# Two-layer trunk: gated spatial MLP, forgetting attention, gated embedding projections

A Trainium2 kernel in Tile, and a series of changes to it. Each change is traced through the code, then its result is given.

The Python loops are fully unrolled; `split` turns an fp32 operand into a high and a low float32r part, and `mm3` forms a product from three matmuls on the tensor engine. In the first layer the passes over `g` handle two channel groups each: `seven_products` builds the u and z halves from products in PSUM banks 0 to 3, `spatial_weights` and `gate_spatial` use banks 4 to 7, and `done` applies the activation. Apart from those of `x_dma`, loads go through the sync engine's queue by `dma`, weights are staged in `RAW` (some at `o_X` in `R1`) and split into `W` by `prefetch`, and per-group spatial data alternates between two sets chosen by `z = g % 2`. The framework derives read-after-write, write-after-read and write-after-write dependencies from the program order and places the semaphores. `queued` adds scheduling edges from the instructions held in `behind` to what its block issues on the same engines.

## The inputs

The reference program's inputs, by name, type and shape:

~~~text
x_prompt: float32 [1, 512, 1024]
x_sample: float32 [8, 16, 1024]
cache_fox_k: float32 [1, 8, 256, 16, 128]
cache_fox_v: float32 [1, 8, 256, 16, 128]
cache_fox_logf: float32 [1, 8, 256, 16]
p_prompt: float32 [2, 1, 512, 256]
p_sample: float32 [2, 8, 16, 256]
norm_pre: float32 [2, 1024]
norm_post: float32 [2, 1024]
gmlp_w_in: float32 [1, 1024, 6144]
gmlp_ln_g: float32 [1, 2048]
gmlp_ln_b: float32 [1, 2048]
gmlp_w_s: float32 [1, 16, 128, 128]
gmlp_b_s: float32 [1, 16, 128]
gmlp_w_out: float32 [1, 2048, 1024]
fox_w_in: float32 [1, 1024, 8208]
fox_b_f: float32 [1, 16]
fox_w_out: float32 [1, 2048, 1024]
ple_w_proj: float32 [2, 256, 1024]
ple_w_gate: float32 [2, 1024, 1024]
~~~

## The kernel

This version passes the check below. Parts that the changes do not touch are left out, as marked.

~~~python
from contextlib import ExitStack, contextmanager
import numpy as np
import concourse.bass as bass
from concourse import mybir
F32 = mybir.dt.float32
F32R = mybir.dt.float32r
AF = mybir.ActivationFunctionType
ALU = mybir.AluOpType
PSUM = bass.MemoryType.PSUM
DRAM = bass.MemoryType.DRAM
P = 128
D = 1024
E = 2048
H = 16
DH = 128
SEQ = 512
NB = 8
TS = 16
PAST = 256
NT = 5
TOK = NT * P
SA = 384
RMS_EPS = 1e-6
LN_EPS = 1e-5
BIG = 1e30
C_ID, C_BLK, C_CM, C_SEL, C_TRI, C_T16, C_M16, C_N = 0, 128, 256, 384, 640, 1152, 1168, 1184
def shape_constants():
    c = np.zeros((P, C_N), np.float32)
# ... lines 29 to 38 left out
def hybrid_trunk(tc, x_prompt, x_sample, ck, cv, clf, p_prompt, p_sample, norm_pre, norm_post,
                 g_win, ln_g, ln_b, w_s, b_s, g_wout, f_win, b_f, f_wout, w_proj, w_gate, consts,
                 y_p, y_s, st_v, fk_p, fv_p, fl_p, fk_s, fv_s, fl_s):
    nc = tc.nc
    NRAW, NW = 3, 5
    N_SMALL = 312
    N_R1 = 17664
    N_WARM = 3
    sbuf = tc.alloc_tile_pool(name="sbuf", bufs=1)
    psum = tc.alloc_tile_pool(name="psum", bufs=1, space=PSUM)
    dram = tc.alloc_tile_pool(name="dram", bufs=1, space=DRAM)
    W = sbuf.tile([P, NW * 2048], F32R, name="W")
    WF = sbuf.tile([P, 256], F32R, name="WF")
    A = sbuf.tile([P, 10240], F32R, name="A")
    RAW = sbuf.tile([P, NRAW * 1024], F32, name="RAW")
    CST = sbuf.tile([P, C_N], F32, name="CST")
    SML = sbuf.tile([P, N_SMALL], F32, name="SML")
    R1 = sbuf.tile([P, N_R1], F32, name="R1")
    def second(name, dt):
        pool = tc.alloc_tile_pool(name=name, bufs=1, reuse_waits="tile")
        return pool, pool.tile([P, 10240], dt, name=name + "_t")
    PB = [psum.tile([P, 512], F32, name=f"pb{i}") for i in range(8)]
    x_sc = dram.tile([NT, P, D], F32, name="x_sc")
    y_sc = dram.tile([H, P, TOK], F32, name="y_sc")
    c_sc = dram.tile([H, SEQ], F32, name="c_sc")
    cs_sc = dram.tile([P, 272], F32, name="cs_sc")
    rs_sc = dram.tile([16, P], F32, name="rs_sc")
    def r1(o, n, p=P):
        return R1[:p, o:o + n]
    def f(ap):
        return ap.bitcast(F32)
    counters = {}
    def ring(name, lst):
        i = counters.get(name, 0)
        counters[name] = i + 1
        return lst[i % len(lst)]
    def bank(lst=(0, 1, 2, 3, 4, 5, 6, 7)):
        return PB[ring(("bank", lst), lst)]
    def small(n=1, keep=False):
        name, first, end = ("kept", 0, 172) if keep else ("small", 172, N_SMALL)
        i = counters.get(name, first)
        if i + n > end:
            assert not keep
            i = first
        counters[name] = i + n
        return SML[:, i:i + n]
    behind = {}
    def dma(out, in_):
        behind["sp"] = nc.sync.dma_start(out=out, in_=in_)
    @contextmanager
    def queued(*engines):
        with ExitStack() as stack:
            for e in engines:
                stack.enter_context(tc.issue_after(behind[e].ins))
            yield
    units = []
    def u_rows(w, r0, c0, k, n):
        units.append((w[r0:r0 + k * P, c0:c0 + n].rearrange("(k p) n -> p k n", p=P), k))
# ... lines 97 to 103 left out
    def u_tail(wout, layer):
        for h in range(2):
            for kk in range(8):
                u_rows(wout[0], kk * 256, h * 512, 2, 512)
        for h in range(2):
            u_rows(w_proj[layer], 0, h * 512, 2, 512)
        for h in range(2):
            for kk in range(4):
                u_rows(w_gate[layer], kk * 256, h * 512, 2, 512)
    u_tail(g_wout, 0)
    for p in range(8):
        for part in (2, 1, 0, 3):
            for kk in range(2):
                u_rows(f_win[0], kk * 512, part * E + p * 256, 4, 256)
    u_tail(f_wout, 1)
    S0, S1 = 16, 48
    SEVEN = (0, 2)
    items = []
    for i in range(len(units)):
        if not S0 <= i < S1 or i % 4 - i % 2 not in SEVEN:
            items.append((i, None))
        elif i % 2 == 0:
            items += [(i, j) for j in range(4)]
    n0 = S1 + 16 + 2 + 8
    few = range(n0, n0 + 64 + 12)
    place, last_use = [], [-1] * (2 * NW)
    state = {"raw": 0, "used": 0}
    def raw_of(i):
        if S0 <= i < S1:
            z = (i - S0 + 1) % 4
            if z == NRAW:
                return r1(o_X, 1024)
        else:
            z = i % NRAW if i < S0 else (i + 1) % NRAW
        return RAW[:, z * 1024:z * 1024 + 1024]
    def fetch(upto):
        while state["raw"] < min(upto, len(units)):
            ap, k = units[state["raw"]]
            dma(raw_of(state["raw"]).rearrange("p (k n) -> p k n", k=k), ap)
            state["raw"] += 1
    def left_operands(i, j):
        (a11, a21), (a12, a22) = ([raw_of(r).rearrange("p (k n) -> p k n", k=4)[:, :, z:z + P] for z in (0, P)] for r in (i, i + 1))
        s2, s3, s1, s4 = (SF[:, z * 512:z * 512 + 512].rearrange("p (k n) -> p k n", k=4) for z in range(4))
        if j == 0:
            for o, a, b, op in ((s1, a21, a22, ALU.add), (s2, s1, a11, ALU.subtract), (s3, a11, a21, ALU.subtract),
                                (s4, a12, s2, ALU.subtract)):
                nc.gpsimd.tensor_tensor(out=o, in0=a, in1=b, op=op)
        return (a11, SF[:, :1024], SF[:, 1024:2048], raw_of(i + 1))[j]
    def prefetch(upto, i0=0):
        while len(place) < min(upto, len(items)):
            i = len(place)
            u, j = items[i]
            taken = {z for k in range(i0, i) for z in place[k]}
            step = 1 if j == 0 else 2
            free = [z for z in range(0, 2 * (NW - (u in few)), step) if not taken & set(range(z, z + step))]
            if not free:
                return
            z = min(free, key=lambda z: max(last_use[z:z + step]))
            place.append(range(z, z + step))
            last_use[z:z + step] = [i] * step
            fetch(u + 1 if j is None else u + 2)
            o, n = z * 1024, step * 512
            hi, lo = W[:, o:o + n], W[:, o + n:o + 2 * n]
            if j is None:
                split(hi, lo, raw_of(u))
            else:
                split(*((x.rearrange("p (k n) -> p k n", k=4) for x in (hi, lo)) if j == 0 else (hi, lo)), left_operands(u, j))
                if u > S0:
                    fetch(u + 4)
    def weights(n):
        i0 = state["used"]
        state["used"] += n
        prefetch(i0 + 2 * NW, i0)
        res = []
        for i in range(i0, i0 + n):
            u, j = items[i]
            k, o, m = units[u][1], place[i][0] * 1024, len(place[i]) * 512
            if j in (1, 2):
                views = [W[:, o + z:o + z + m].rearrange("p (a k n) -> p k a n", a=2, k=k) for z in (0, m)]
            else:
                views = [W[:, o + z:o + z + m].rearrange("p (k n) -> p k n", k=k) for z in (0, m)]
            res.append(tuple(views))
        return res
    def seven_left():
        for j in range(4):
            (w,) = weights(1)
            for a in range(1 if j == 0 else 2):
                yield tuple(z[:, :, a] if j in (1, 2) else z[:, :, a * P:(a + 1) * P] for z in w)
    def mm3(out, lhs, rhs, start, stop):
        (lh, ll), (rh, rl) = lhs, rhs
        nc.tensor.matmul(out, lh, rh, start=start, stop=False)
        nc.tensor.matmul(out, lh, rl, start=False, stop=False)
        nc.tensor.matmul(out, ll, rh, start=False, stop=stop)
    ident = CST[:, C_ID:C_ID + P]
    blk = CST[:, C_BLK:C_BLK + P]
    causal = CST[:, C_CM:C_CM + P]
    tri = CST[:, C_TRI:C_TRI + 512]
    mhalf = small(keep=True)
    nc.vector.memset(mhalf, -0.5)
    def split(hi, lo, src):
        nc.scalar.activation(out=hi, in_=src, func=AF.Copy)
        nc.vector.tensor_tensor(out=lo, in0=src, in1=f(hi), op=ALU.subtract)
    def rstd_of(ss, eps, mean=False, keep=False):
        t = small()
        if mean:
            nc.vector.tensor_scalar(out=t, in0=ss, scalar1=eps, scalar2=None, op0=ALU.add)
        else:
            nc.vector.tensor_scalar(out=t, in0=ss, scalar1=1.0 / D, scalar2=eps, op0=ALU.mult, op1=ALU.add)
        q = small(keep=keep)
        nc.gpsimd.tensor_tensor(out=q, in0=t, in1=mhalf, op=ALU.pow)
        return q
    def tok_rows(prompt, sample, t):
        return prompt[t * P:(t + 1) * P] if t < 4 else sample
    xin_p, xin_s = x_prompt[0], x_sample.rearrange("b q d -> (b q) d")
    yo_p, yo_s = y_p[0], y_s.rearrange("b q d -> (b q) d")
    def transposed_split(src, hi_of, lo_of, banks):
        for c in range(2):
            b = bank(banks)
            for j in range(4):
                nc.tensor.transpose(out=b[:, j * P:(j + 1) * P], in_=src[:, (4 * c + j) * P:(4 * c + j + 1) * P], identity=ident)
            bv = b.rearrange("p (k n) -> p k n", k=4)
            split(hi_of(c), lo_of(c), bv)
    def norm_to_hT(x, junk, xn, gpre, t, banks):
        ss = small()
        nc.scalar.activation(out=junk, in_=x, func=AF.Square, accum_out=ss)
        rs = rstd_of(ss, RMS_EPS)
        nc.vector.scalar_tensor_tensor(out=xn, in0=x, scalar=rs, in1=gpre, op0=ALU.mult, op1=ALU.mult)
        transposed_split(xn, lambda c: h_hi[:, 4 * c:4 * c + 4, t * P:(t + 1) * P],
                         lambda c: h_lo[:, 4 * c:4 * c + 4, t * P:(t + 1) * P], banks)
    h_hi, h_lo = (A[:, z:z + 5120].rearrange("p (k n) -> p k n", k=8) for z in (0, 5120))
    def h_at(k, a, b):
        return h_hi[:, k, a:b], h_lo[:, k, a:b]
    SPLITS = ((0, SA), (SA, TOK))
    def channel_steps(ws, hh, banks, splits=SPLITS):
        out = [bank(banks), bank(banks)]
        for k in range(8):
            w = [z[:, k % 4, hh * P:(hh + 1) * P] for z in ws[k // 4]]
            for (a, b), o in zip(splits, out):
                mm3(o[:, :b - a], w, h_at(k, a, b), k == 0, k == 7)
            yield 0.9
        return out
    def run(steps):
        while True:
            try:
                next(steps)
            except StopIteration as e:
                return e.value
    def channel_unit(ws, hh, banks):
        return run(channel_steps(ws, hh, banks, ((0, TOK // 2), (TOK // 2, TOK))))
    def interleave(steps, pieces):
        now, todo = 0.0, sorted(pieces, key=lambda x: x[0])
        for took in steps:
            now += took
            while todo and todo[0][0] <= now:
                todo.pop(0)[1]()
        for _, piece in todo:
            piece()
    pool2, R2 = second("r2a", F32)
    def r2(o, n, p=P):
        return R2[:p, o:o + n]
    def x_dma(eng, t, h):
        eng.dma_start(out=r2(t * D + h * 512, 512), in_=tok_rows(xin_p, xin_s, t)[:, h * 512:(h + 1) * 512])
# ... lines 266 to 284 left out
    for t in range(NT):
# ... lines 286 to 290 left out
        sq = small()
        nc.vector.tensor_tensor(out=sq, in0=ss[0], in1=ss[1], op=ALU.add)
        rs = rstd_of(sq, RMS_EPS)
        for h in range(2):
# ... lines 295 to 300 left out
    HT = TOK // 2
    pool2.release()
    pool2 = tc.alloc_tile_pool(name="r2t", bufs=1, reuse_waits="tile")
    TB = pool2.tile([P, 7680], F32R, name="tb")
    SF = pool2.tile([P, 2560], F32, name="sf")
    def quarter(i, j):
        return tuple(z[:, 4 * i:4 * i + 4, j * HT:(j + 1) * HT] for z in (h_hi, h_lo))
    def right_sum(i):
        return tuple(TB[:, z:z + 4 * HT].rearrange("p (k n) -> p k n", k=4) for z in (i * 2560, i * 2560 + 1280))
    b11, b12, b21, b22, t_a, t_b = (r1(10240 + z * 1280, 1280).rearrange("p (k n) -> p k n", k=4) for z in (0, 1, 2, 3, 4, 0))
    def right_operands():
        for q, (i, j) in zip((b11, b12, b21, b22), ((0, 0), (0, 1), (1, 0), (1, 1))):
            hi, lo = quarter(i, j)
            nc.vector.tensor_tensor(out=q, in0=f(hi), in1=f(lo), op=ALU.add)
        for o, a, b, dst in ((t_a, b12, b11, 0), (t_b, b22, t_a, 1), (b21, b21, t_b, 2), (b12, b22, b12, None)):
            nc.vector.tensor_tensor(out=o, in0=a, in1=b, op=ALU.subtract)
            if dst is not None:
                split(*right_sum(dst), o)
    def v_at(p, t):
        return r1(p * 2560 + t * 512, 512)
    lng, lnb = small(16, keep=True), small(16, keep=True)
    def spatial_constants():
# ... lines 323 to 325 left out
        dma(gb[16:32], ln_b[0].rearrange("(g c) -> g c", c=P))
        dma(wa, w_s[0].rearrange("g i j -> i g j"))
        nc.vector.tensor_reduce(out=sums[0:64], in_=wa[0:64, :, 0:64], op=ALU.add, axis=mybir.AxisListType.X)
        nc.vector.tensor_reduce(out=sums[64:128], in_=wa[64:128], op=ALU.add, axis=mybir.AxisListType.X)
        b = bank()
        nc.tensor.transpose(out=b[:, :32], in_=gb[:32], identity=ident[:32, :32])
# ... lines 332 to 334 left out
        nc.scalar.activation(out=rows, in_=b[:16, 32:160], func=AF.Copy)
        dma(rs_sc, rows)
    stats = [small(24, keep=True) for _ in range(NT)]
    for p in range(4):
        if p == 2:
            with queued("act", "dve", "sp"):
                spatial_constants()
        out = [bank((0, 1, 2, 3, 4, 5, 6, 7)) for _ in range(NT)]
        for kk in range(4):
            (w,) = weights(1)
            for t in range(NT):
                for j in range(2):
                    k = 2 * kk + j
                    mm3(out[t], h_at(k, t * P, (t + 1) * P), (w[0][:, j], w[1][:, j]), k == 0, k == 7)
            if (p, kk) == (1, 1):
                with queued("act", "dve"):
                    right_operands()
            if (p, kk) == (3, 1):
                split(*quarter(0, 1), b12)
        for t in range(NT):
            behind["act"] = nc.scalar.activation(out=v_at(p, t), in_=out[t], func=AF.Gelu_apprx_tanh)
            behind["dve"] = nc.vector.bn_stats(out=stats[t][:, 6 * p:6 * p + 6], in_=v_at(p, t))
    def load_ln(p):
        dma(r1(o_ln, 512), ln_g[0, p * 512:(p + 1) * 512].partition_broadcast(P))
        dma(r1(o_ln + 512, 512), ln_b[0, p * 512:(p + 1) * 512].partition_broadcast(P))
    with queued("sp"):
        load_ln(0)
    fetch(S0 + 4)
    mu, rs, shift = [], [], []
    for t in range(NT):
        mv = small(2, keep=True)
        nc.vector.bn_aggr(out=mv, in_=stats[t].rearrange("p (a b) -> p a b", b=6))
        mu.append(mv[:, 0:1])
        rs.append(rstd_of(mv[:, 1:2], LN_EPS, mean=True, keep=True))
        if t < 4:
            shift.append(small(keep=True))
            nc.vector.scalar_tensor_tensor(out=shift[t], in0=mv[:, 0:1], scalar=-1.0, in1=rs[t], op0=ALU.mult, op1=ALU.mult)
    def layer_norm_panel(p):
        for t in range(4):
            nc.scalar.activation(out=v_at(p, t), in_=v_at(p, t), func=AF.Identity, scale=rs[t], bias=shift[t])
        v = v_at(p, 4)
        nc.vector.scalar_tensor_tensor(out=v, in0=v, scalar=mu[4], in1=r1(o_ln, 512), op0=ALU.subtract, op1=ALU.mult)
        nc.vector.scalar_tensor_tensor(out=v, in0=v, scalar=rs[4], in1=r1(o_ln + 512, 512), op0=ALU.mult, op1=ALU.add)
        dma(st_v[0].rearrange("b q e -> (b q) e")[:, p * 512:(p + 1) * 512], v)
        if p < 3:
            load_ln(p + 1)
    T = 10240
    o_u, o_tz = T, T + 1280
    o_wsr, o_wm, o_ws, o_bs, o_ax, o_A = (T + 2560 + z for z in (0, 256, 512, 768, 1024, 1152))
    w16 = r1(o_A, 256).rearrange("p (g j) -> p g j", g=16)
    assert o_A + 256 <= o_X
    for b in range(NB):
        dma(w16[b * TS:(b + 1) * TS], w_s[0, :, :TS, :TS].rearrange("g i j -> i g j"))
    for z in range(2):
        nc.gpsimd.memset(r1(o_wm + z * P, P)[64:128, 0:64], 0.0)
    SPA = (4, 5, 6, 7)
    spb = SF[:, 2048 + HT:2048 + HT + P], r1(o_th + HT, P)
    def spatial_weights(g):
        z = g % 2
        raw, wm, ws, ax = r1(o_wsr + z * P, P), r1(o_wm + z * P, P), r1(o_ws + z * P, P), r1(o_ax, P)
        dma(raw, w_s[0, g])
        dma(r1(o_bs + z * P, P), b_s[0, g].partition_broadcast(P))
        dma(spb[z], rs_sc[g].partition_broadcast(P))
        nc.vector.scalar_tensor_tensor(out=spb[z], in0=spb[z], scalar=lnb[:, g:g + 1], in1=r1(o_bs + z * P, P), op0=ALU.mult, op1=ALU.add)
        nc.vector.tensor_tensor(
            out=ax.rearrange("p (b j) -> p b j", b=NB), in0=blk.rearrange("p (b j) -> p b j", b=NB),
            in1=w16[:, g:g + 1, :].broadcast_to([P, NB, TS]), op=ALU.mult)
        b = bank(SPA)
        nc.tensor.transpose(out=b[:, :P], in_=raw, identity=ident)
        nc.tensor.transpose(out=b[:, P:2 * P], in_=ax, identity=ident)
        nc.scalar.activation(out=wm[0:64, :], in_=b[0:64, 0:P], func=AF.Copy)
        nc.scalar.activation(out=wm[64:128, 64:128], in_=b[64:128, 64:P], func=AF.Copy)
        nc.scalar.activation(out=ws, in_=b[:, P:2 * P], func=AF.Copy)
    def uv_of(g):
        return r1(o_u + (g % 2) * TOK, TOK), r1(o_tz + (g % 2) * TOK, TOK)
    def y0_at(g):
        return r1(g // 4 * 2560, 2560).rearrange("p (t n) -> p t n", t=NT)[:, :, (g % 4) * P:(g % 4 + 1) * P]
    m1, u2, u3 = (r1(o_sum + z * HT, HT) for z in range(3))
    HALF = (slice(0, HT), slice(HT, TOK))
    UZ = (0, 1, 2, 3)
    def seven_products(into, done):
        rights = (quarter(0, 0), right_sum(1), quarter(0, 1), right_sum(0), quarter(1, 1), quarter(1, 0), right_sum(2))
        def total(i, j, a, b):
            nc.vector.tensor_tensor(out=into(i, j), in0=a, in1=b, op=ALU.add)
            done(i, j, into(i, j))
        for n, (w, right) in enumerate(zip(seven_left(), rights)):
            o = bank(UZ)[:, :HT]
            for k in range(4):
                mm3(o, (w[0][:, k], w[1][:, k]), (right[0][:, k], right[1][:, k]), k == 0, k == 3)
            if n == 0:
                nc.scalar.activation(out=m1, in_=o, func=AF.Copy)
            elif n == 1:
                nc.vector.tensor_tensor(out=u2, in0=m1, in1=o, op=ALU.add)
            elif n == 2:
                nc.vector.tensor_tensor(out=u3, in0=u2, in1=o, op=ALU.add)
            elif n == 3:
                total(1, 1, u3, o)
                nc.vector.tensor_tensor(out=u2, in0=u2, in1=o, op=ALU.add)
            elif n == 4:
                total(0, 1, u2, o)
            elif n == 5:
                total(0, 0, m1, o)
            else:
                total(1, 0, u3, o)
    def eight_products(done):
        wz = weights(2)
        for i in range(2):
            for j, o in enumerate(channel_unit(wz, i, UZ)):
                done(i, j, o[:, :HT])
    def gate_spatial(g):
        u, tz = uv_of(g)
        nc.vector.scalar_tensor_tensor(out=tz, in0=tz, scalar=0.5, in1=u, op0=ALU.mult, op1=ALU.mult)
        z = g % 2
        wm, ws, bs = r1(o_wm + z * P, P), r1(o_ws + z * P, P), r1(o_bs + z * P, P)
        b0, b1 = bank(SPA), bank(SPA)
        pnl, c0 = g // 4, (g % 4) * P
        for t in range(4):
            nc.tensor.matmul(b0[:, t * P:(t + 1) * P], v_at(pnl, t)[:, c0:c0 + P], wm, start=True, stop=True)
        nc.tensor.matmul(b1[:, :P], v_at(pnl, 4)[:, c0:c0 + P], ws, start=True, stop=True)
        y = y0_at(g)
        nc.vector.scalar_tensor_tensor(out=y[:, :4], in0=b0.rearrange("p (t i) -> p t i", t=4), scalar=lng[:, g:g + 1],
                                       in1=spb[z].unsqueeze(1).broadcast_to([P, 4, P]), op0=ALU.mult, op1=ALU.add)
        nc.vector.tensor_tensor(
            out=y[:, 4].rearrange("p (t i) -> p t i", t=NB), in0=b1[:, :P].rearrange("p (t i) -> p t i", t=NB),
            in1=bs[:, :TS].unsqueeze(1).broadcast_to([P, NB, TS]), op=ALU.add)
        nc.vector.tensor_tensor(out=y, in0=y, in1=tz.rearrange("p (t i) -> p t i", t=NT), op=ALU.mult)
        if g + 2 < 16:
            spatial_weights(g + 2)
    def finish_u(g, i, j, c):
        nc.scalar.activation(out=uv_of(g + i)[0][:, HALF[j]], in_=c, func=AF.Gelu_apprx_tanh)
    def finish_z(g, i, j, c):
        th = (r1(o_th, HT), SF[:, 2048:2048 + HT])[j]
        behind["act"] = nc.scalar.activation(out=th, in_=c, func=AF.Tanh, scale=0.5)
        behind["dve"] = nc.vector.scalar_tensor_tensor(out=uv_of(g + i)[1][:, HALF[j]], in0=th, scalar=1.0, in1=c, op0=ALU.add, op1=ALU.mult)
    layer_norm_panel(0)
    spatial_weights(0)
    spatial_weights(1)
    for g in range(0, 16, 2):
        for part, finish in ((0, finish_u), (1, finish_z)):
            if 2 * part in SEVEN:
                seven_products(lambda i, j: uv_of(g + i)[part][:, HALF[j]], lambda i, j, c: finish(g, i, j, c))
            else:
                eight_products(lambda i, j, c: finish(g, i, j, c))
        if g < 6:
            with queued("act", "dve"):
                layer_norm_panel(1 + g // 2)
        for i in range(2):
            gate_spatial(g + i)
    def tail(layer, y_at, first_banks, attention=None):
        nonlocal pool2
        last = layer == 1
        x1 = [r1(t * D, D) for t in range(NT)]
        pp = [r1(5120 + t * D, D) for t in range(NT)]
        o0 = [r1(10240 + t * 512, 512) for t in range(NT)]
        o_xn, o_tmp, o_tg = 10240, 13824, 14848
        gpost, gpre = r1(12800, D), r1(15872, D)
        pr = [r1(14848 + t * 256, 256) for t in range(NT)]
        pT = [A[:, z:z + 2 * TOK].rearrange("p (k n) -> p k n", k=2) for z in (7680, 7680 + 2 * TOK)]
        psf = p_sample[layer].rearrange("b q d -> (b q) d")
        def embedding_input(banks):
            for t in range(NT):
                dma(pr[t], tok_rows(p_prompt[layer, 0], psf, t))
            dma(gpost, norm_post[layer].partition_broadcast(P))
            for t in range(NT):
                b = bank(banks)
                for k in range(2):
                    nc.tensor.transpose(out=b[:, k * P:(k + 1) * P], in_=pr[t][:, k * P:(k + 1) * P], identity=ident)
                bv = b[:, :256].rearrange("p (k n) -> p k n", k=2)
                split(pT[0][:, :, t * P:(t + 1) * P], pT[1][:, :, t * P:(t + 1) * P], bv)
        if not last:
            embedding_input((5, 6, 7))
        def y_part(i, z):
            o = (i // 2) % 3 * 2560 + (i % 2) * 1280 + z * TOK
            return A[:, o:o + TOK]
        ready = 0
        def split_y(upto):
            nonlocal ready
            while ready < min(upto, 32):
                y, parts = y_at(ready % 16, ready // 16), (y_part(ready, 0), y_part(ready, 1))
                split(*(parts if last else (x.rearrange("p (t n) -> p t n", t=NT) for x in parts)), y)
                ready += 1
        ss = []
        halves = (first_banks, (5, 6, 7, 0, 1))
        def out_steps(h, kks):
            out = [PB[i] for i in halves[h]]
            for kk in kks:
                (w,) = weights(1)
                split_y(min(2 * kk + 4, 14) if attention and h == 0 and kk < 7 else 16 * h + 2 * kk + 6)
                if h == 1 and kk == 2 and last:
                    embedding_input((2, 3, 4))
                if h == 1 and kk == 5:
                    for t in range(NT):
                        dma(x1[t], tok_rows(xin_p, xin_s, t) if not last else x_sc[t])
                for t in range(NT):
                    for j in range(2):
                        g = 2 * kk + j
                        i, ts = 16 * h + g, slice(t * P, (t + 1) * P)
                        mm3(out[t], (y_part(i, 0)[:, ts], y_part(i, 1)[:, ts]), (w[0][:, j], w[1][:, j]), g == 0, g == 15)
                    yield 1.36
        for h in range(2):
            out = [PB[i] for i in halves[h]]
            if h == 0 and attention:
                interleave(out_steps(0, range(7)), attention)
                run(out_steps(0, (7,)))
            else:
                run(out_steps(h, range(8)))
            if h == 0:
                for t in range(NT):
                    nc.scalar.activation(out=o0[t], in_=out[t], func=AF.Copy)
                    s = small()
                    junk = r1(o_tmp, 512) if not last else o_junk
                    nc.scalar.activation(out=junk, in_=o0[t], func=AF.Square, accum_out=s)
                    ss.append(s)
        pw = weights(2)
        def embed(t):
            for h in range(2):
                b = PB[4]
                for k in range(2):
                    mm3(b, (pT[0][:, k, t * P:(t + 1) * P], pT[1][:, k, t * P:(t + 1) * P]), (pw[h][0][:, k], pw[h][1][:, k]), k == 0, k == 1)
                nc.scalar.activation(out=pp[t][:, h * 512:(h + 1) * 512], in_=b, func=AF.Copy)
        pool2.release()
        pool2, X = second("r2x", F32R) if not last else second("r2z", F32R)
        x1T = [[X[:, t * 2048 + z:t * 2048 + z + D].rearrange("p (k n) -> p k n", k=8) for z in (0, D)] for t in range(NT)]
        for t in range(NT):
            o1 = out[t]
            tm = r1(o_tmp + (t % 2) * 512, 512)
            s1 = small()
            nc.scalar.activation(out=tm, in_=o1, func=AF.Square, accum_out=s1)
            s = small()
            nc.vector.tensor_tensor(out=s, in0=s1, in1=ss[t], op=ALU.add)
            rs = rstd_of(s, RMS_EPS)
            nc.vector.scalar_tensor_tensor(out=tm, in0=o1, scalar=rs, in1=gpost[:, 512:], op0=ALU.mult, op1=ALU.mult)
            nc.vector.scalar_tensor_tensor(out=o0[t], in0=o0[t], scalar=rs, in1=gpost[:, :512], op0=ALU.mult, op1=ALU.mult)
            nc.vector.tensor_tensor(out=x1[t][:, :512], in0=x1[t][:, :512], in1=o0[t], op=ALU.add)
            nc.vector.tensor_tensor(out=x1[t][:, 512:], in0=x1[t][:, 512:], in1=tm, op=ALU.add)
            transposed_split(x1[t], lambda c: x1T[t][0][:, 4 * c:4 * c + 4], lambda c: x1T[t][1][:, 4 * c:4 * c + 4], (2, 3))
        for t in range(NT):
            embed(t)
        if not last:
            dma(gpre, norm_pre[1].partition_broadcast(P))
        for h in range(2):
            gw = weights(4)
            for t in range(NT):
                b = bank((0, 1, 2, 3, 4))
# ... lines 579 to 582 left out
                nc.scalar.activation(out=tg, in_=b, func=AF.Tanh, scale=0.5)
                nc.vector.scalar_tensor_tensor(out=tg, in0=tg, scalar=1.0, in1=pp[t][:, cs], op0=ALU.add, op1=ALU.mult)
                nc.vector.scalar_tensor_tensor(out=x1[t][:, cs], in0=tg, scalar=0.5, in1=x1[t][:, cs], op0=ALU.mult, op1=ALU.add)
                if last:
                    dma(tok_rows(yo_p, yo_s, t)[:, cs], x1[t][:, cs])
# ... lines 588 to 592 left out
    PRJ, ATT = (0, 1, 2, 3), (4, 5, 6)
    RA, RC, RD = 0, 15424, 10240
# ... lines 595 to 597 left out
    def tmpa(n, p=P):
        nonlocal o
        res = r2(o, n, p)
        o += n
        return res
# ... lines 603 to 606 left out
    bfb = tmpa(H)
    dma(bfb, b_f[0].partition_broadcast(P))
    cc = tmpa(256).rearrange("p (t b h) -> p t b h", t=2, b=NB)
    for t in range(2):
# ... lines 611 to 622 left out
    def forget_logits():
        for (a, b) in SPLITS:
            pb = bank(ATT)
            for k in range(8):
                hi, lo = h_at(k, a, b)
                if k == 0:
                    nc.tensor.matmul(pb[:32, :b - a], wf[:, k], hi, start=True, stop=False)
                nc.tensor.matmul(pb[:H, :b - a], wf[:, k, :H], lo, start=False, stop=False)
                if k > 0:
                    nc.tensor.matmul(pb[:32, :b - a], wf[:, k], hi, start=False, stop=(k == 7))
            nc.scalar.activation(out=fT[:, a:b], in_=pb[:32, :b - a], func=AF.Copy)
    def log_forget():
# ... lines 635 to 637 left out
        nc.vector.tensor_copy(out=ft, in_=pb[:, :NT * 32].rearrange("p (t c h) -> p t c h", t=NT, c=2))
        nc.vector.tensor_tensor(out=fx3, in0=ft[:, :, 0], in1=ft[:, :, 1], op=ALU.add)
        nc.vector.tensor_tensor(out=fx3, in0=fx3, in1=bfb.unsqueeze(1).broadcast_to([P, NT, H]), op=ALU.add)
        nc.vector.scalar_tensor_tensor(out=fa, in0=fx, scalar=-1.0, in1=fx, op0=ALU.mult, op1=ALU.max)
        nc.scalar.activation(out=fe, in_=fa, func=AF.Exp, scale=-1.0)
        nc.vector.tensor_scalar(out=fu, in0=fe, scalar1=1.0, scalar2=None, op0=ALU.add)
        nc.scalar.activation(out=fl, in_=fu, func=AF.Ln)
        nc.vector.scalar_tensor_tensor(out=fe, in0=fu, scalar=-1.0, in1=fe, op0=ALU.add, op1=ALU.subtract)
        nc.vector.reciprocal(out=fu, in_=fu)
        nc.vector.tensor_tensor(out=fe, in0=fe, in1=fu, op=ALU.mult)
        nc.vector.tensor_tensor(out=fl, in0=fl, in1=fe, op=ALU.subtract)
        nc.vector.scalar_tensor_tensor(out=lft, in0=fx, scalar=0.0, in1=fl, op0=ALU.min, op1=ALU.subtract)
        dma(fl_p[0, 0].rearrange("(t p) h -> p t h", p=P), lf3[:, :4])
        dma(fl_s[0].rearrange("b q h -> (b q) h"), lf3[:, 4])
# ... lines 652 to 668 left out
    def v_of(p):
        return r1(RA + (p % 2) * 4608, 1280).rearrange("p (t n) -> p t n", t=NT)
    def q_of(h):
        return r1(RA + ((h // 2) % 2) * 4608 + 1280 + (h % 2) * 512, 512)
    def k_of(h):
        return r1(RA + ((h // 2) % 2) * 4608 + 2304 + (h % 2) * 512, 512)
    def z_of(h):
        return r1(RA + ((h // 2) % 2) * 4608 + 3328 + (h % 2) * TOK, TOK)
    def qpad(h):
        return r1(RA + 9216 + ((h // 2) % 2) * 512 + (h % 2) * 256, 256).rearrange("p (b h q) -> p b h q", b=NB, h=2)
# ... lines 679 to 684 left out
    def kn_of(h):
        return r1(o_kn + ((h // 2) % 2) * 256 + (h % 2) * P, P)
    nc.gpsimd.memset(r1(RA + 9216, 1024), 0.0)
    fv_rows = lambda p, t: (fv_p[0, 0, t * P:(t + 1) * P, 2 * p:2 * p + 2, :] if t < 4
                            else fv_s[0, :, :, 2 * p:2 * p + 2, :].rearrange("b q h d -> (b q) h d"))
    def project_v(p):
        v = v_of(p)
        ws = weights(2)
        for t in range(NT):
            b = bank(PRJ)
            for k in range(8):
                w = ws[k // 4]
                mm3(b[:, :256], h_at(k, t * P, (t + 1) * P), (w[0][:, k % 4], w[1][:, k % 4]), k == 0, k == 7)
                if k % 2:
                    yield 0.72
            nc.scalar.activation(out=v[:, t], in_=b[:, :256], func=AF.Copy)
            dma(fv_rows(p, t), v[:, t].rearrange("p (h d) -> p h d", h=2))
    def project_k(p):
        ws = weights(2)
        for hh in range(2):
            h = 2 * p + hh
            a, b = yield from channel_steps(ws, hh, PRJ)
            kt, kn = k_of(h), kn_of(h)
            nc.scalar.activation(out=kt[:, :SA], in_=a[:, :SA], func=AF.Copy)
# ... lines 709 to 717 left out
    def project_q(p):
        ws = weights(2)
        for hh in range(2):
            h = 2 * p + hh
            a, b = yield from channel_steps(ws, hh, PRJ)
            q, qp = q_of(h), qpad(h)
            nc.scalar.activation(out=q[:, :SA], in_=a[:, :SA], func=AF.Copy, scale=scale)
            nc.scalar.activation(out=q[:, SA:], in_=b[:, :P], func=AF.Copy, scale=scale)
            nc.vector.tensor_scalar(out=qp[:, :, hh, :], in0=b[:, P:2 * P].rearrange("p (b q) -> p b q", b=NB),
                                    scalar1=scale, scalar2=None, op0=ALU.mult)
    def project_z(p):
        ws = weights(2)
        for hh in range(2):
            tz = z_of(2 * p + hh)
            banks = yield from channel_steps(ws, hh, PRJ)
            for (a, b), ps in zip(SPLITS, banks):
                nc.scalar.activation(out=tz[:, a:b], in_=ps[:, :b - a], func=AF.Tanh, scale=0.5)
                nc.vector.scalar_tensor_tensor(out=tz[:, a:b], in0=tz[:, a:b], scalar=1.0, in1=ps[:, :b - a], op0=ALU.add, op1=ALU.mult)
    def project(p, parts):
        for part in parts:
            yield from part(p)
    def y_of(h):
        return r1(o_y0 if h % 2 == 0 else o_y1, TOK)
    def prompt_pieces(h):
        p, hh = h // 2, h % 2
# ... lines 743 to 746 left out
        O = PB[7]
        prs, pts = {}, {}
        def load():
            dma(w0, c_sc[h].partition_broadcast(P))
        def setup():
            split(kh, kl, k)
            split(qh, ql, q)
            nc.vector.tensor_tensor(
                out=w1.rearrange("p (t j) -> p t j", t=4), in0=w0.rearrange("p (t j) -> p t j", t=4),
                in1=causal.unsqueeze(1).broadcast_to([P, 4, P]), op=ALU.add)
        def scores(i):
            n = (i + 1) * P
            d = slice(i * P, n)
            S = bank(ATT)
            if i:
                mm3(S[:, :n], (qh[:, d], ql[:, d]), (kh[:, :n], kl[:, :n]), True, True)
            else:
                nc.tensor.matmul(S[:, :n], q[:, d], k[:, :n], start=True, stop=True)
            pr = prs[i] = ring("P", (r2(o_P, 512), r2(o_P + 512, 512), r1(o_P2, 512)))
            m = small()
            init = -3e38
            if i:
                m0 = small()
                nc.vector.tensor_tensor_reduce(out=pr[:, :i * P], in0=S[:, :i * P], in1=w0[:, :i * P], scale=1.0, scalar=init,
                                               op0=ALU.subtract, op1=ALU.max, accum_out=m0)
                init = m0
            nc.vector.tensor_tensor_reduce(out=pr[:, d], in0=S[:, d], in1=w1[:, d], scale=1.0, scalar=init,
                                           op0=ALU.subtract, op1=ALU.max, accum_out=m)
            nm, sm = small(), small()
            nc.vector.tensor_scalar(out=nm, in0=m, scalar1=-1.0, scalar2=None, op0=ALU.mult)
# ... lines 777 to 780 left out
        def turn(i):
            n, pr = (i + 1) * P, prs[i]
            tb = bank(ATT)
            for j in range(i + 1):
                nc.tensor.transpose(out=tb[:, j * P:(j + 1) * P], in_=pr[:, j * P:(j + 1) * P], identity=ident)
            pt = pts[i] = r1(o_PT + ring("PT", (0, 1)) * 512, 512)
            nc.scalar.activation(out=pt[:, :n], in_=tb[:, :n], func=AF.Copy)
        def values(i):
            d, pt = slice(i * P, (i + 1) * P), pts[i]
            for j in range(i + 1):
                nc.tensor.matmul(O[:, d], v[:, j, hh * P:(hh + 1) * P], pt[:, j * P:(j + 1) * P], start=(j == 0), stop=(j == i))
            if i == 3:
                nc.vector.scalar_tensor_tensor(out=y_of(h)[:, :512], in0=O, scalar=0.5, in1=z_of(h)[:, :512], op0=ALU.mult, op1=ALU.mult)
        return load, setup, scores, turn, values
    def kv_of(p, bg):
        i = 2 * p + bg
        kr = r2(o_K, 2048).rearrange("p (h b n) -> p h b n", h=2, b=4)
        kt = r2(o_KT, 2176).rearrange("p (h b k) -> p h b k", h=2, b=4)
        vv = [r2(o_V + (2 * i + z) % 3 * 1024, 1024).rearrange("p (b t n) -> p b t n", b=2, t=2) for z in range(2)]
        return kr, kt, vv
    def load_k(p, bg):
        kr, _, _ = kv_of(p, bg)
        for hh in range(2):
            for qd in range(4):
                d = slice(qd * 32, (qd + 1) * 32)
                dma(kr[d, hh].rearrange("p b (c d) -> p (b c) d", d=32),
                    ck[0, 4 * bg:4 * bg + 4, :, 2 * p + hh, d].rearrange("b (c j) d -> j (b c) d", j=32))
    def load_v(p, bg):
        for z, vv in enumerate(kv_of(p, bg)[2]):
            b = 4 * bg + 2 * z
            dma(vv.rearrange("p b t n -> p (b t) n"), cv[0, b:b + 2, :, 2 * p:2 * p + 2, :].rearrange("b (t k) h d -> k (b t) (h d)", k=P))
    def turn_k(p, bg):
        kr, kt, _ = kv_of(p, bg)
        for hh in range(2):
            for bl in range(4):
                nc.vector.transpose(out=kt[:, hh, bl, :PAST], in_=kr[:, hh, bl])
            nc.gpsimd.tensor_copy(out=kt[:, hh, :, PAST:], in_=kn_of(2 * p + hh)[:, 64 * bg:64 * bg + 64].rearrange("p (b k) -> p b k", b=4))
    def sample_pieces(p, bg):
# ... lines 819 to 825 left out
        def masks():
            dma(Wc, cs_sc[16 * p + 8 * bg:16 * p + 8 * bg + 8].unsqueeze(1).broadcast_to([8, TS, 272]))
            nc.gpsimd.tensor_tensor(out=Wc[:, PAST:], in0=Wc[:, PAST:], in1=CST[:, C_M16:C_M16 + TS], op=ALU.add)
        def scores():
            S = bank(ATT)
# ... lines 831 to 846 left out
        def turn():
            tb = bank(ATT)
            for j, o_ in enumerate((0, P, 272)):
                nc.tensor.transpose(out=tb[:, j * P:(j + 1) * P], in_=pr[:, o_:o_ + P], identity=ident)
            nc.scalar.activation(out=pt, in_=tb[:, :384], func=AF.Copy)
        def values():
            O = bank(ATT)
            nc.tensor.matmul(O[:, :256], pt[:, 256:], v_of(p)[:, 4], start=True, stop=False)
            for t in range(2):
                for bl in range(4):
                    nc.tensor.matmul(O[32 * bl:32 * bl + 32, :256], pt[:, t * P + 32 * bl:t * P + 32 * bl + 32],
                                     vv[bl // 2][:, bl % 2, t], start=False, stop=(t == 1))
            nc.scalar.activation(out=os_, in_=O[:, :256], func=AF.Copy, scale=kept["ri"])
# ... lines 860 to 871 left out
    def prompt_times(h, t0, step):
        load, setup, scores, turn, values = prompt_pieces(h)
        res = [(t0 - 12, load), (t0 - step + 0.1, setup)]
        for i in range(4):
            for after, f in ((0, scores), (7.5, turn), (12.5, values)):
                res.append((t0 + step * i + after, lambda f=f, i=i: f(i)))
        return res
    def sample_times(p, bg, t0):
        masks, scores, turn, values, gate = sample_pieces(p, bg)
        return [(t0 - 10, masks), (t0, scores), (t0 + 7.5, turn), (t0 + 12.5, values), (t0 + 17.5, gate)]
    def kv_times(p, bg, t0):
        return [(t0 - 2, lambda: load_v(p, bg)), (t0 - 4, lambda: turn_k(p, bg))]
    def store_y(p):
        for hh in range(2):
            dma(y_sc[2 * p + hh], y_of(2 * p + hh))
    def y_again(g, half):
        if g >= 14:
            return y_of(g)
        if half == 0 and 7 <= g < 11:
            return f(A[:, 7680 + (g - 7) * TOK:7680 + (g - 6) * TOK])
        return r1(g * TOK, TOK) if g < 7 else r2((g - 7) * TOK, TOK)
    def load_y(heads, half):
        for g in heads:
            dma(y_again(g, half), y_sc[g])
    PARTS = (project_v, project_k, project_q, project_z)
# ... lines 897 to 913 left out
    ATT = (5, 6)
# ... lines 915 to 920 left out
_INS = ['x_prompt', 'x_sample', 'cache_fox_k', 'cache_fox_v', 'cache_fox_logf', 'p_prompt', 'p_sample', 'norm_pre', 'norm_post',
        'gmlp_w_in', 'gmlp_ln_g', 'gmlp_ln_b', 'gmlp_w_s', 'gmlp_b_s', 'gmlp_w_out', 'fox_w_in', 'fox_b_f', 'fox_w_out',
        'ple_w_proj', 'ple_w_gate']
_OUTS = [(1, 512, 1024), (8, 16, 1024), (1, 8, 16, 2048), (1, 1, 512, 16, 128), (1, 1, 512, 16, 128), (1, 1, 512, 16),
         (1, 8, 16, 16, 128), (1, 8, 16, 16, 128), (1, 8, 16, 16)]
def kernel(**inputs):
# ... lines 927 to 934 left out
    for name, a in arrays.items():
        args.append(nc.dram_tensor(name, a.shape, mybir.dt.from_np(a.dtype), kind="ExternalInput").ap())
    for i, shape in enumerate(_OUTS):
        args.append(nc.dram_tensor(f"out_{i}", shape, F32, kind="ExternalOutput").ap())
# ... lines 939 to 943 left out
~~~

## The check

Each version is built for the chip and then run in the instruction-level simulator with its race detector on. The run must end, and the outputs must be finite and agree with the reference within bounds. A version can fail by a data race (a PSUM bank conflict among them), a semaphore race, a deadlock, NaN or inf, wrong values, a read of memory that it has not written, or a refusal by the build. The simulator fills memory that was never written with NaN and refuses most reads of bytes that still belong to an earlier tile. Tile gives a tile its slot at its first write; tiles of one tag take their slots in the order in which the code first writes them, while other ready work may be reordered; a deadlock over slots is found when the kernel is built.

## Change 1, to the kernel above

This one passes the check and is taken as given; a later change starts from it.

~~~diff
--- before.py
+++ after.py
@@ -415,7 +415,7 @@
     def seven_products(into, done):
         rights = (quarter(0, 0), right_sum(1), quarter(0, 1), right_sum(0), quarter(1, 1), quarter(1, 0), right_sum(2))
         def total(i, j, a, b):
-            nc.vector.tensor_tensor(out=into(i, j), in0=a, in1=b, op=ALU.add)
+            behind["dve"] = nc.vector.tensor_tensor(out=into(i, j), in0=a, in1=b, op=ALU.add)
             done(i, j, into(i, j))
         for n, (w, right) in enumerate(zip(seven_left(), rights)):
             o = bank(UZ)[:, :HT]
~~~

## Change 2, to the kernel above

~~~diff
--- before.py
+++ after.py
@@ -389,6 +389,11 @@
         nc.gpsimd.memset(r1(o_wm + z * P, P)[64:128, 0:64], 0.0)
     SPA = (4, 5, 6, 7)
     spb = SF[:, 2048 + HT:2048 + HT + P], r1(o_th + HT, P)
+    def spatial_loads(g):
+        z = g % 2
+        dma(r1(o_wsr + z * P, P), w_s[0, g])
+        dma(r1(o_bs + z * P, P), b_s[0, g].partition_broadcast(P))
+        dma(spb[z], rs_sc[g].partition_broadcast(P))
     def spatial_weights(g):
         z = g % 2
         raw, wm, ws, ax = r1(o_wsr + z * P, P), r1(o_wm + z * P, P), r1(o_ws + z * P, P), r1(o_ax, P)
@@ -467,14 +472,18 @@
         behind["act"] = nc.scalar.activation(out=th, in_=c, func=AF.Tanh, scale=0.5)
         behind["dve"] = nc.vector.scalar_tensor_tensor(out=uv_of(g + i)[1][:, HALF[j]], in0=th, scalar=1.0, in1=c, op0=ALU.add, op1=ALU.mult)
     layer_norm_panel(0)
-    spatial_weights(0)
-    spatial_weights(1)
+    spatial_loads(0)
+    spatial_loads(1)
     for g in range(0, 16, 2):
         for part, finish in ((0, finish_u), (1, finish_z)):
             if 2 * part in SEVEN:
                 seven_products(lambda i, j: uv_of(g + i)[part][:, HALF[j]], lambda i, j, c: finish(g, i, j, c))
             else:
                 eight_products(lambda i, j, c: finish(g, i, j, c))
+            if part == 0:
+                with queued("act", "dve"):
+                    spatial_weights(g)
+                    spatial_weights(g + 1)
         if g < 6:
             with queued("act", "dve"):
                 layer_norm_panel(1 + g // 2)
~~~

The change adds `spatial_loads`, calls it for 0 and 1 before the loop in place of `spatial_weights`, and calls `spatial_weights` for both groups after part 0, queued. Two things are to be checked: whether `spb[z]` is freshly loaded from `rs_sc` before every scaling by `lnb`, and whether the queued calls complete `wm`, `ws` and `bs` for `g` before `gate_spatial(g)` reads them, without a scheduling cycle.

Every `spatial_weights` call still begins with its three loads, among them `dma(spb[z], rs_sc[g].partition_broadcast(P))`, and only then scales `spb[z]` in place by `lnb[:, g:g + 1]`. There are 30 calls: 16 in the new block and 14 from `gate_spatial`, so groups 2 to 15 are prepared twice. Each scaling has its own load in front of it, and the tracked write-after-write and read-after-write dependencies keep that order. No scaled value is scaled again; `spatial_loads(0)` and `spatial_loads(1)` only write the same rows earlier.

With `z = g % 2`, the block fills set 0 for `g` and set 1 for `g + 1`. `gate_spatial(g)` follows in program order, reads `wm`, `ws` and `bs`, and calls `spatial_weights(g + 2)` only after those reads.

At the block, `behind` holds the last Gelu and `bn_stats` of the v panels in the first pass, and the previous pass's `finish_z` instructions afterwards. Both stand earlier in program order, as does the source of every data dependency. All edges point forward, so no cycle exists.

Verdict: it passes the check.

Result: the version passed the check.

## Change 3, on top of change 2

~~~diff
--- before.py
+++ after.py
@@ -397,9 +397,6 @@
     def spatial_weights(g):
         z = g % 2
         raw, wm, ws, ax = r1(o_wsr + z * P, P), r1(o_wm + z * P, P), r1(o_ws + z * P, P), r1(o_ax, P)
-        dma(raw, w_s[0, g])
-        dma(r1(o_bs + z * P, P), b_s[0, g].partition_broadcast(P))
-        dma(spb[z], rs_sc[g].partition_broadcast(P))
         nc.vector.scalar_tensor_tensor(out=spb[z], in0=spb[z], scalar=lnb[:, g:g + 1], in1=r1(o_bs + z * P, P), op0=ALU.mult, op1=ALU.add)
         nc.vector.tensor_tensor(
             out=ax.rearrange("p (b j) -> p b j", b=NB), in0=blk.rearrange("p (b j) -> p b j", b=NB),
@@ -464,9 +461,9 @@
             in1=bs[:, :TS].unsqueeze(1).broadcast_to([P, NB, TS]), op=ALU.add)
         nc.vector.tensor_tensor(out=y, in0=y, in1=tz.rearrange("p (t i) -> p t i", t=NT), op=ALU.mult)
         if g + 2 < 16:
-            spatial_weights(g + 2)
+            spatial_loads(g + 2)
     def finish_u(g, i, j, c):
-        nc.scalar.activation(out=uv_of(g + i)[0][:, HALF[j]], in_=c, func=AF.Gelu_apprx_tanh)
+        behind["act"] = nc.scalar.activation(out=uv_of(g + i)[0][:, HALF[j]], in_=c, func=AF.Gelu_apprx_tanh)
     def finish_z(g, i, j, c):
         th = (r1(o_th, HT), SF[:, 2048:2048 + HT])[j]
         behind["act"] = nc.scalar.activation(out=th, in_=c, func=AF.Tanh, scale=0.5)
~~~

The change removes the three loads from `spatial_weights`, makes `gate_spatial` call `spatial_loads(g + 2)`, and records the activation of `finish_u` in `behind["act"]`. Two things are to be checked: whether each group's `raw`, `bs` and `spb[z]` are loaded once and `spb[z]` scaled once before `gate_spatial` reads them, and whether the loads for `g + 2` overwrite those buffers only after group `g` has finished with them.

`spatial_loads` is called twice before the loop and, under `if g + 2 < 16:`, 14 times from `gate_spatial`: 16 calls, one per group. `spatial_weights` is now called only after part 0, for `g` and `g + 1` in eight passes: also 16. The loads of a group stand before its scaling in program order, and the read-after-write dependency makes the scaling wait for them. `spb[z]` is therefore `rs_sc[g]` times `lnb` plus `bs`, once. `th` ends at `SF` column 2367 and `spb[0]` begins at 2368, so `finish_z` leaves it alone.

Group `g` uses `raw` in its transpose, and `bs` and `spb[z]` last in `gate_spatial(g)`. `spatial_loads(g + 2)` is the closing statement there, after those reads, and `g + 1` has the other set. The write-after-read wait is taken before the loads are dispatched: the Trainium skill's page "DMA: Bandwidth & Descriptors" puts such waits on the issuing sequencer.

The newly recorded Gelu of `finish_u` precedes the block, so the queue edges also point forward.

Verdict: it passes the check.

Result: the version passed the check.

## Change 4, on top of change 1

~~~diff
--- before.py
+++ after.py
@@ -1,3 +1,4 @@
+import itertools
 from contextlib import ExitStack, contextmanager
 import numpy as np
 import concourse.bass as bass
@@ -143,10 +144,10 @@
             state["raw"] += 1
     def left_operands(i, j):
         (a11, a21), (a12, a22) = ([raw_of(r).rearrange("p (k n) -> p k n", k=4)[:, :, z:z + P] for z in (0, P)] for r in (i, i + 1))
-        s2, s3, s1, s4 = (SF[:, z * 512:z * 512 + 512].rearrange("p (k n) -> p k n", k=4) for z in range(4))
+        s1, s4, s2, s3 = (SF[:, z * 512:z * 512 + 512].rearrange("p (k n) -> p k n", k=4) for z in range(4))
         if j == 0:
-            for o, a, b, op in ((s1, a21, a22, ALU.add), (s2, s1, a11, ALU.subtract), (s3, a11, a21, ALU.subtract),
-                                (s4, a12, s2, ALU.subtract)):
+            for o, a, b, op in ((s1, a21, a22, ALU.add), (s2, s1, a11, ALU.subtract), (s4, a12, s2, ALU.subtract),
+                                (s3, a11, a21, ALU.subtract)):
                 nc.gpsimd.tensor_tensor(out=o, in0=a, in1=b, op=op)
         return (a11, SF[:, :1024], SF[:, 1024:2048], raw_of(i + 1))[j]
     def prefetch(upto, i0=0):
@@ -185,10 +186,13 @@
             res.append(tuple(views))
         return res
     def seven_left():
-        for j in range(4):
-            (w,) = weights(1)
-            for a in range(1 if j == 0 else 2):
-                yield tuple(z[:, :, a] if j in (1, 2) else z[:, :, a * P:(a + 1) * P] for z in w)
+        (w,) = weights(1)
+        yield tuple(z[:, :, :P] for z in w)
+        for a, w in itertools.product(range(2), weights(2)):
+            yield tuple(z[:, :, a] for z in w)
+        (w,) = weights(1)
+        for a in range(2):
+            yield tuple(z[:, :, a * P:(a + 1) * P] for z in w)
     def mm3(out, lhs, rhs, start, stop):
         (lh, ll), (rh, rl) = lhs, rhs
         nc.tensor.matmul(out, lh, rh, start=start, stop=False)
@@ -392,9 +396,6 @@
     def spatial_weights(g):
         z = g % 2
         raw, wm, ws, ax = r1(o_wsr + z * P, P), r1(o_wm + z * P, P), r1(o_ws + z * P, P), r1(o_ax, P)
-        dma(raw, w_s[0, g])
-        dma(r1(o_bs + z * P, P), b_s[0, g].partition_broadcast(P))
-        dma(spb[z], rs_sc[g].partition_broadcast(P))
         nc.vector.scalar_tensor_tensor(out=spb[z], in0=spb[z], scalar=lnb[:, g:g + 1], in1=r1(o_bs + z * P, P), op0=ALU.mult, op1=ALU.add)
         nc.vector.tensor_tensor(
             out=ax.rearrange("p (b j) -> p b j", b=NB), in0=blk.rearrange("p (b j) -> p b j", b=NB),
~~~

The change reorders the sums in `SF`, makes `seven_left` take two weight items at once and alternate between them, and removes the three loads from `spatial_weights`. Two things are to be checked: whether each left operand that `seven_left` yields meets its partner in `rights` and its branch on `n`, and whether `raw`, `bs` and `spb[z]` hold group `g`'s data when `spatial_weights(g)` reads them.

`SF` now holds s1, s4 in columns 0 to 1023 and s2, s3 in 1024 to 2047. `itertools.product(range(2), weights(2))` turns the items fastest, so `seven_left` yields a11, s1, s2, s4, s3, a12, a22. `rights` and the branches on `n` still expect a11, s2, s3, s1, s4, a12, a22: s1 meets `right_sum(1)`, s2 `quarter(0, 1)`, s4 `right_sum(0)` and s3 `quarter(1, 1)`. That fault yields finite wrong sums, which only a comparison after the run can show.

`spatial_weights(0)` is called before the loop, and its three loads are gone. Its first instruction scales in place with `in0=spb[z]`, and `spb[0]` is `SF` columns 2368 to 2495. `left_operands` writes columns 0 to 2047 and `finish_z` 2048 to 2367; the removed load from `rs_sc` was what filled `spb[0]`. `raw` and `bs`, at `R1` columns 12800 and 13568, lie inside `b21` (12800 to 14079), which `right_operands` wrote, so they hold stale data. The scaling's `spb[0]` operand is unwritten, and this read stops the run before any outputs are compared.

Verdict: it reads memory that it has not written, or goes out of bounds.

Result: the version read memory that it had not written, or went out of bounds.

~~~text
RuntimeError: Attempt to read data for sbuf tensor sf_223 (id: 15) accessed memory that's uninitialized
~~~

## Change 5, to the kernel above

~~~diff
--- before.py
+++ after.py
@@ -475,6 +475,10 @@
                 seven_products(lambda i, j: uv_of(g + i)[part][:, HALF[j]], lambda i, j, c: finish(g, i, j, c))
             else:
                 eight_products(lambda i, j, c: finish(g, i, j, c))
+            if part == 0:
+                with queued("act", "dve"):
+                    spatial_weights(g)
+                    spatial_weights(g + 1)
         if g < 6:
             with queued("act", "dve"):
                 layer_norm_panel(1 + g // 2)
~~~

The change calls `spatial_weights(g)` and `spatial_weights(g + 1)` after part 0 of each loop pass, queued behind `act` and `dve`, and keeps the existing calls. Two things are to be checked: whether a repeated call reloads `spb[z]` before scaling it by `lnb` again, and whether the rewritten `wm`, `ws` and `bs` hold group `g`'s values when `gate_spatial(g)` reads them.

The loads remain inside `spatial_weights`, so each call issues `dma(spb[z], rs_sc[g].partition_broadcast(P))` before the in-place scaling. The calls run 0, 1, 0, 1, 2, 3, 2, 3 and so on: 2 before the loop, 16 in the new block, 14 from `gate_spatial`, 32 in all. A repeated call's load overwrites the value that the first call scaled, and the scaling waits for that load by read-after-write. Each result is `rs_sc[g]` times `lnb` plus `bs`, with one factor.

The repeat also reloads `raw` from `w_s[0, g]` and `bs` from `b_s[0, g]`, and recomputes `ax` from `w16`, so `wm` and `ws` receive group `g`'s values again. The copies into `wm` skip the block that `memset` zeroed. Part 1 then writes z in `R1` columns 11520 to 12799, below `o_wsr` at 12800. `gate_spatial(g)` reads set `g % 2` before its own `spatial_weights(g + 2)` overwrites it. The instructions in `behind` all precede the block, so its edges point forward like the data dependencies.

Verdict: it passes the check.

Result: the version passed the check.

## Change 6, on top of change 2

~~~diff
--- before.py
+++ after.py
@@ -397,9 +397,6 @@
     def spatial_weights(g):
         z = g % 2
         raw, wm, ws, ax = r1(o_wsr + z * P, P), r1(o_wm + z * P, P), r1(o_ws + z * P, P), r1(o_ax, P)
-        dma(raw, w_s[0, g])
-        dma(r1(o_bs + z * P, P), b_s[0, g].partition_broadcast(P))
-        dma(spb[z], rs_sc[g].partition_broadcast(P))
         nc.vector.scalar_tensor_tensor(out=spb[z], in0=spb[z], scalar=lnb[:, g:g + 1], in1=r1(o_bs + z * P, P), op0=ALU.mult, op1=ALU.add)
         nc.vector.tensor_tensor(
             out=ax.rearrange("p (b j) -> p b j", b=NB), in0=blk.rearrange("p (b j) -> p b j", b=NB),
@@ -420,7 +417,7 @@
     def seven_products(into, done):
         rights = (quarter(0, 0), right_sum(1), quarter(0, 1), right_sum(0), quarter(1, 1), quarter(1, 0), right_sum(2))
         def total(i, j, a, b):
-            nc.vector.tensor_tensor(out=into(i, j), in0=a, in1=b, op=ALU.add)
+            behind["dve"] = nc.vector.tensor_tensor(out=into(i, j), in0=a, in1=b, op=ALU.add)
             done(i, j, into(i, j))
         for n, (w, right) in enumerate(zip(seven_left(), rights)):
             o = bank(UZ)[:, :HT]
~~~

The change removes the three loads from `spatial_weights` and records the adding instruction of `total` in `behind["dve"]`. Two things are to be checked: whether the instructions queued behind the recorded sum can be ordered without a cycle, and whether for every group `raw`, `bs` and `spb[z]` receive that group's data, with `spb[z]` scaled by `lnb` only once, before `gate_spatial` reads the results.

At the block after part 0, `behind["dve"]` is the sum of `total(1, 0, u3, o)`, since `finish_u` records nothing, and `behind["act"]` comes from the v panels or the previous pass's `finish_z`. Both precede the queued instructions in program order, and every data dependency points forward too. The edges close no cycle.

`spatial_loads` is called for 0 and 1 only. `spatial_weights` has lost its loads, and `gate_spatial` still ends in `spatial_weights(g + 2)`. Groups 0 and 1 come out right: one load, one scaling. `gate_spatial(0)` then calls `spatial_weights(2)`, where `raw` and `bs` still hold group 0 and `spb[0]` holds group 0's scaled result c0. It becomes c0·lnb2 + b0. After part 0 of pass 2 the block scales it again: (c0·lnb2 + b0)·lnb2 + b0, where rs2·lnb2 + b2 is needed.

`wm` is likewise the transpose of group 0's `raw`. Every byte involved had been written before it was read, so nothing stops the run, but groups 2 to 15 are gated with `wm` and `bs` of groups 0 and 1 and with a rescaled `spb[z]` (`ws` still comes from `w16`), and the outputs built on them are wrong.

Verdict: it gives wrong values.

Result: the version gave wrong values.

~~~text
output 0 (1, 512, 1024): relative error 6.771e-01 (under 2e-2 is asked for); farthest at (0, 62, 294): -3.0389585494995117 for 3.9488561153411865
output 1 (8, 16, 1024): relative error 7.921e-02 (under 2e-2 is asked for); farthest at (2, 1, 559): -2.191739797592163 for -3.45123291015625
output 2 (1, 8, 16, 2048): relative error 5.865e-07 (under 2e-2 is asked for); farthest at (0, 4, 12, 1036): 3.3449361324310303 for 3.3449454307556152
output 3 (1, 1, 512, 16, 128): relative error 5.794e-01 (under 2e-2 is asked for); farthest at (0, 0, 452, 3, 102): 2.0934054851531982 for -1.1534501314163208
output 4 (1, 1, 512, 16, 128): relative error 5.797e-01 (under 2e-2 is asked for); farthest at (0, 0, 101, 15, 92): -2.0634584426879883 for 1.7472201585769653
[cut]
~~~
